# A change to a kernel

A Trainium2 kernel in Tile. Each change is traced through the code before it is run; then its result is given, and at the end why.

## The inputs

From the reference program:

~~~python
D_MODEL = 1024
BATCH = 1
SEQ = 512
DEPTH = 2
N_A = DEPTH // 2
N_B = DEPTH - N_A
PLE_DIM = 256
RWKV_HEAD = 64
RWKV_HEADS = D_MODEL // RWKV_HEAD
DECAY_LORA = 64
ICLR_LORA = 64
GN_EPS = 64e-5
DIFF_HEAD = 64
DIFF_HEADS = D_MODEL // (2 * DIFF_HEAD)
ROPE_DIMS = DIFF_HEAD // 4
ROPE_THETA = 500000.0
Q_BLOCK = 128
NORM_EPS = 1e-6
SUBLN_EPS = 1e-5
kernel_name = 'yoco_rwkv7_diffattn_sandwich_ple'
_drawn_inputs = setup_inputs
def setup_inputs(seed: int = 0) -> dict:
    key = jax.random.key(seed)
    ks = iter(jax.random.split(key, 32))
    D, f32 = D_MODEL, jnp.float32
    nrm = lambda shape, scale: jax.random.normal(next(ks), shape, f32) * scale
    gain = lambda shape: 1.0 + nrm(shape, 0.02)
    return {
        'x': nrm((BATCH, SEQ, D), 1.0),
        'p': nrm((DEPTH, BATCH, SEQ, PLE_DIM), 1.0),
        'norm_pre': gain((DEPTH, D)),
        'norm_post': gain((DEPTH, D)),
        'a_mu': jax.random.uniform(next(ks), (N_A, 6, D), f32),
        'a_w_in': nrm((N_A, 4, D, D), D ** -0.5),
        'a_w0': jax.random.uniform(next(ks), (N_A, D), f32, -6.0, 1.0),
        'a_w1': nrm((N_A, D, DECAY_LORA), D ** -0.5),
        'a_w2': nrm((N_A, DECAY_LORA, D), 0.1),
        'a_a0': nrm((N_A, D), 0.5),
        'a_a1': nrm((N_A, D, ICLR_LORA), D ** -0.5),
        'a_a2': nrm((N_A, ICLR_LORA, D), 0.5 * ICLR_LORA ** -0.5),
        'a_k_k': 1.0 + nrm((N_A, D), 0.1),
        'a_k_a': 1.0 + nrm((N_A, D), 0.1),
        'a_r_k': nrm((N_A, RWKV_HEADS, RWKV_HEAD), 0.1),
        'a_lnx_g': gain((N_A, D)),
        'a_lnx_b': nrm((N_A, D), 0.02),
        'a_w_out': nrm((N_A, D, D), D ** -0.5),
        'kv_norm': gain((D,)),
        'kv_w': nrm((D, 2 * D), D ** -0.5),
        'b_w_in': nrm((N_B, D, 2 * D), D ** -0.5),
        'b_lambda': nrm((N_B, 4, DIFF_HEAD), 0.1),
        'b_subln': gain((N_B, 2 * DIFF_HEAD)),
        'b_w_out': nrm((N_B, D, D), D ** -0.5),
        'ple_w': nrm((DEPTH, PLE_DIM, D), PLE_DIM ** -0.5),
        'ple_gate': nrm((DEPTH, D, D), D ** -0.5),
        'ple_norm': gain((DEPTH, D)),
    }
def setup_inputs(seed=0):
    import zlib
    import numpy as np
    out = dict(_drawn_inputs(seed))
    spreads = {}
    factors = {'norm_post': 3.214,
     'a_lnx_g': 3.786,
     'a_lnx_b': 3.379,
     'kv_norm': 3.918,
     'b_subln': 7.176,
     'ple_norm': 3.329}
    for name, (base, spread) in spreads.items():
        noise = np.random.default_rng([zlib.crc32(name.encode()), seed]).standard_normal(out[name].shape)
        drawn = base * np.exp(spread * noise) if base else spread * noise
        out[name] = jnp.asarray(drawn.astype(out[name].dtype))
    for name, factor in factors.items():
        out[name] = (out[name] * factor).astype(out[name].dtype)
    return out
~~~

## The kernel

This version passes the check below. Parts that the changes do not touch are left out, as marked.

~~~python
import math
from contextlib import ExitStack
import concourse.bass as bass
import concourse.tile as tile
from concourse import mybir
from concourse._compat import with_exitstack
F32 = mybir.dt.float32
F32R = mybir.dt.float32r
AF = mybir.ActivationFunctionType
ALU = mybir.AluOpType
AX = mybir.AxisListType
PSUM = bass.MemoryType.PSUM
P = 128
D = 1024
S = 512
NT = D // P
NB = S // P
CH = 64
NC = S // CH
HN = 64
PLE = 256
DECAY = math.exp(-0.5)
GN_EPS = 64e-5
# ... lines 24 to 28 left out
class Streams:
# ... lines 30 to 34 left out
    def add(self, gen, prio=5, t=0.0):
        x = [gen, t, t, next(gen, None), prio, (None, 0.0)]
        self.st.append(x)
        self.st.sort(key=lambda y: y[4])
        return x
    def settle(self, x):
        fresh = False
        while x[3] is not None and x[3][0] in ("set", "wait", "take", "free", "spawn"):
# ... lines 43 to 63 left out
    def run(self, until=None):
        while True:
            while any([self.settle(x) for x in list(self.st)]):
                pass
            self.st = [x for x in self.st if x[3] is not None]
            if not self.st or (until and all(x[3] is None for x in until)):
                return
            best = None
            for x in self.st:
                if x[3][0] not in ("wait", "take"):
                    eng = x[3][0].rstrip("!")
                    lat = 0.0 if x[5][0] == eng == "PE" else x[5][1]
                    t = max(x[1] + lat, self.clock.get(eng, 0.0))
                    if best is None or t < best[0]:
                        best = (t, x)
            assert best, [(x[0].__name__, x[3]) for x in self.st] + [(k_, len(v)) for k_, v in self.slots.items()]
            t, x = best
            step, weight = x[3]
            eng = step.rstrip("!")
            self.clock[eng] = t + weight
            lat = self.LATENCY.get(eng, 0.15)
            x[2] = max(x[2], t + weight + lat)
            if step == eng:
                x[1], x[5] = t + weight, (eng, lat)
            x[3] = next(x[0], None)
class Core:
    def __init__(self, tc, ctx):
        self.tc, self.nc = tc, tc.nc
        self.uid = 0
        self.const = ctx.enter_context(tc.tile_pool(name="const", bufs=1))
    def name(self, tag):
        self.uid += 1
        return f"{tag}_{self.uid}"
    def tile(self, pool, shape, tag, dt=F32, bufs=None):
        kw = {} if bufs is None else {"bufs": bufs}
        return pool.tile(shape, dt, name=self.name(tag), tag=tag, **kw)
def bc(ap, shape):
    return ap.to_broadcast(shape)
@with_exitstack
def yoco_kernel(ctx: ExitStack, tc: tile.TileContext, I, out, dbg=None):
    nc = tc.nc
    k = Core(tc, ctx)
    cp = k.const
    T = k.tile
# ... lines 108 to 114 stand in the diff
    ring = ctx.enter_context(pool("ring"))
    wlp = ctx.enter_context(pool("wl"))
    hp = ctx.enter_context(pool("hp"))
# ... lines 118 to 125 stand in the diff
        return T(ring, shape, "R", dt, bufs=N_R)
    def RAW(shape):
        return T(wlp, shape, "RAW", F32, bufs=N_RAW)
    def WL(shape, dt=F32R):
        return T(wlp, shape, "WL", dt, bufs=N_W)
    def WH(shape, dt=F32R):
        return T(wlp, shape, "WH", dt, bufs=N_WH)
    def HT(shape, dt=F32):
        return T(hp, shape, "H", dt, bufs=N_H)
    sc = Streams(dict(NBUF, R=N_R, RAW=N_RAW, H=N_H, WL=N_W, WH=N_WH))
    manual = tc.manual_schedule(engines={e.engine for e in (nc.tensor, nc.vector, nc.scalar, nc.gpsimd)})
    manual.__enter__()
    def cload(name, shape, p=cp, eng=None):
        t = T(p, shape, name)
        (eng or nc.sync).dma_start(t, I[name])
        return t
    vec = cload("vec", [P, NVEC, NT], eng=nc.gpsimd)
    ident = cload("ident", [P, P], eng=nc.gpsimd)
# ... lines 144 to 150 left out
    def rsqrt(pl, ssum, scale, eps, n, tag):
        m = T(pl, [P, n], tag + "m", bufs=4)
        r = T(pl, [P, n], tag + "r", bufs=4)
        yield "DVE", 0.1
        nc.vector.tensor_scalar(m, ssum, scale, eps, ALU.mult, ALU.add)
        yield "Pool", 0.35 + 0.15 * n
        nc.gpsimd.tensor_tensor(r, m, half[:, :n], ALU.pow)
        return r
    def mm3(ps, ah, al, bh, bl, first=True, last=True):
        nc.tensor.matmul(ps, ah, bh, start=first, stop=False)
        nc.tensor.matmul(ps, ah, bl, start=False, stop=False)
        nc.tensor.matmul(ps, al, bh, start=False, stop=last)
    W, wants = {}, []
    def want(key, src, shape, hi="R", eng="DVE", scale=None, after=None):
        wants.append((key, src, shape, hi, eng, scale, after))
    def w_load():
        for key, src, shape, _, _, _, after in wants:
            if after is not None:
                yield "wait", after
# ... lines 170 to 175 left out
        for key, _, shape, hp_, eng, scale, _ in wants:
# ... lines 177 to 184 left out
                (nc.vector if eng == "DVE" else nc.gpsimd).tensor_sub(lo, f, hi.bitcast(F32))
# ... lines 186 to 196 left out
    def want_t(key, src, halves, scale=None, after=None):
# ... lines 198 to 200 left out
    def want_f(key, src, eng="DVE"):
        for e in range(NT):
            want((key, e), src[e], [P, NT, P], "WH", eng)
    def dense_t(key, hf, act, evac, order=range(NB), ready=None, prio=1):
        for n, tb in enumerate(order):
# ... lines 206 to 222 left out
    def dense_f(key, act, ready, evac, prio=1):
        for e in range(NT):
            yield "wait", ("W", key, e)
            yield "take", "pd", 1
            wh, wl = W[key, e]
            ps = bank("pd")
            for d in range(NT):
                if e == 0:
                    yield "wait", ready + (d // 2,)
                yield "PE", 0.65
                mm3(ps, wh[:, d, :], wl[:, d, :], *act(d), d == 0, d == NT - 1)
            yield "free", "WL", 1
            yield "free", "WH", 1
            yield "spawn", evac(e, ps), prio
# ... lines 237 to 245 stand in the diff
        yield "DMA", 2.0
        nc.sync.dma_start(xt[tb], I["x"][tb])
        yield "take", "R", 1
        sq = R([P, D])
        ss = T(small, [P, 1], "ss")
        yield "ACT", 0.95
# ... lines 252 to 260 stand in the diff
            yield "take", "pw", 1
            ps = bank("pw")
            if d % 2 == 0:
                yield "take", "R", 2
                xh.append(R([P, 2, S]))
                dx.append(R([P, 2, S]))
            for tb in range(NB):
# ... lines 268 to 277 stand in the diff
        nc.scalar.activation(x_, ps, AF.Copy, scale=vcol(V_G, d))
        yield "free", "pw", 1
        yield "DVE", 0.7
        nc.vector.tensor_sub(y_[:, 1:], x_[:, 0 : S - 1], x_[:, 1:])
# ... lines 282 to 314 stand in the diff
        return h[:, d % 2, :], l[:, d % 2, :]
# ... lines 316 to 324 stand in the diff
        yield "DMA", 1.4
        nc.sync.dma_start(w1, I["w1a1"])
        yield "DVE", 1.1
        nc.vector.tensor_mul(
            m1.rearrange("p d (c e) -> p d c e", c=2),
            w1.rearrange("p d (c e) -> p d c e", c=2),
            bc(vec[:, V_MU + 4 : V_MU + 6, :].rearrange("p c d -> p d c").unsqueeze(3), [P, NT, 2, 64]),
        )
        yield "take", "pS", 1
        ps = bank("pS")
        for d in range(NT):
            yield "wait", ("xh", d)
            yield "PE", 1.71
            nc.tensor.matmul(ps, w1[:, d, :], xh[d // 2][:, d % 2, :], start=(d == 0), stop=False)
            nc.tensor.matmul(ps, m1[:, d, :], dx[d // 2][:, d % 2, :], start=False, stop=(d == NT - 1))
        yield "free", "R", 2
        yield "take", "H", 1
        t = HT([P, S])
        yield "ACT", 0.9
# ... lines 344 to 355 stand in the diff
        nc.sync.dma_start(raw, I["w2a2"])
        yield "ACT", 0.95
        nc.scalar.copy(h, raw)
        yield "Pool", 2.1
        nc.gpsimd.tensor_sub(l, raw, h.bitcast(F32))
        yield "free", "R", 1
        w2.append((h, l))
        yield "set", ("lora",)
    vmean = T(cp, [P, NB, 16], "vmean")
    def v_evac(hf, tb, ps, bank_="pd"):
        tv = ps.rearrange("p (h v) -> p h v", v=HN)
        sm = vmean[:, tb, 8 * hf : 8 * hf + 8]
        yield "DVE", 0.6
        nc.vector.tensor_reduce(sm, tv, AX.X, ALU.add)
# ... lines 370 to 381 left out
    def v_first():
# ... lines 383 to 385 left out
        ps = [bank(t) for t in tags]
        for d in range(NT):
            yield "wait", ("mix", "v", d // 2)
# ... lines 389 to 391 left out
            for tb in range(NB):
                yield "PE", 0.65
                mm3(ps[tb], *v_act(d, tb), wh[:, d % 2, :], wl[:, d % 2, :], d == 0, d == NT - 1)
            if d % 2 == 1:
                yield "free", "WL", 1
                yield "free", "R", 1
        for tb in range(NB):
            yield "spawn", v_evac(0, tb, ps[tb], tags[tb]), 1
# ... lines 400 to 416 stand in the diff
        yield "DVE", 0.4
        nc.vector.tensor_scalar(der[:, 0, :], vec[:, V_W0, :], 0.5, None, ALU.mult)
        nc.vector.tensor_scalar(der[:, 1, :], vec[:, V_A0, :], 0.5, None, ALU.mult)
        nc.vector.tensor_scalar(der[:, 2, :], vec[:, V_KA, :], 0.5, None, ALU.mult)
        nc.vector.tensor_scalar(der[:, 3, :], vec[:, V_KA, :], -0.5, 1.0, ALU.mult, ALU.add)
    def v4(ap):
        return ap.rearrange("p (a b j) -> p a b j", b=2, j=CH)
    def v2(ap):
        return ap.rearrange("p (a b) -> p a b", b=P)
    DA = {}
    def decay(i):
        esl = slice(i * P, (i + 1) * P)
        yield "take", "H", 4
        pf, pi, ta, sq = HT([P, NC, 65]), HT([P, NC, CH]), HT([P, S]), HT([P, S])
        DA[i] = (pf, pi, ta, sq)
        yield "take", "pA", 1
# ... lines 433 to 439 stand in the diff
        nc.scalar.activation(
            pf[:, :, 1:], psw.rearrange("p (c j) -> p c j", j=CH), AF.Tanh, scale=0.5, bias=der[:, 0, i : i + 1]
        )
        yield "free", "pA", 1
# ... lines 444 to 450 stand in the diff
        nc.scalar.activation(ta, psa, AF.Tanh, scale=0.5, bias=der[:, 1, i : i + 1])
        yield "free", "pA", 1
        fl = pf.rearrange("p c j -> p (c j)")
        yield "DVE", 0.65
        nc.vector.tensor_tensor_scan(fl, scanm, fl, 0.0, ALU.mult, ALU.add)
        yield "ACT", 0.5
        nc.scalar.activation(pi, pf[:, :, 1:], AF.Exp, scale=0.5 * DECAY)
        yield "ACT", 0.5
        nc.scalar.activation(pf, pf, AF.Exp, scale=-0.5 * DECAY)
        yield "DVE!", 0.08
        nc.vector.tensor_copy(pcall[:, :, i], pf[:, :, 64])
        yield "set", ("decay", i)
    def decays():
        yield "wait", ("lora",)
        for i in range(NT):
            yield from decay(i)
    def k_evac(i, pk):
# ... lines 468 to 473 left out
        A, B = ar[:, :, 1:3, :], bk[:, :, 1:3, :]
        A2, B2 = (t.rearrange("p a b j -> p a (b j)") for t in (A, B))
        yield "ACT!", 0.48
        nc.scalar.activation(sq, pk, AF.Square, scale=vcol(V_KK, i))
        yield "take", "pS", 1
        pn = bank("pS")
        yield "ACT", 0.48
        nc.scalar.activation(A, v4(pk), AF.Copy, scale=vcol(V_KK, i))
        yield "PE!", 0.3
        for tb in range(NB):
            nc.tensor.matmul(pn[:, 2 * tb : 2 * tb + 2], sq[:, tb * P : (tb + 1) * P], hsel, start=True, stop=True)
        yield "DVE", 0.6
        nc.vector.scalar_tensor_tensor(B2, v2(ta), 1.0, A2, ALU.add, ALU.mult)
        yield "DVE", 0.34
        nc.vector.tensor_scalar(ta, ta, der[:, 2, i : i + 1], der[:, 3, i : i + 1], ALU.mult, ALU.add)
# ... lines 489 to 501 stand in the diff
        yield "ACT!", 0.48
        nc.scalar.activation(cb, bc(c2.unsqueeze(3), [P, NB, 2, HN]), AF.Copy, scale=-1.0)
        piv = pi.rearrange("p (a b) j -> p a b j", b=2)
        pfv = pf.rearrange("p (a b) j -> p a b j", b=2)
        yield "DVE", 0.6
        nc.vector.scalar_tensor_tensor(
            B2, B2, 0.5, pi.rearrange("p (a b) j -> p a (b j)", b=2), ALU.mult, ALU.mult
        )
        yield "take", "pS", 1
        pcb = bank("pS")
        yield "PE!", 0.45
        for tb in range(NB):
            nc.tensor.transpose(pcb[:, tb * P : (tb + 1) * P], cb[:, tb], ident)
        yield "DVE", 0.6
# ... lines 516 to 529 stand in the diff
        nc.gpsimd.tensor_mul(rr, rr, pfv[:, :, :, 1:65])
        yield "free", "pS", 1
        yield "free", "H", 4
        yield "set", ("key", i)
    def k_proj():
        yield from dense_f("k", lambda d: mix_at("k", d), ("mix", "k"), k_evac)
        yield "free", "R", 8
    for tb in range(NB):
        sc.add(x_in(tb), 0)
    sc.add(derive(), 1)
    sc.add(x_norm(), 1)
    sc.add(lora(), 2)
    sc.add(mix(2, "v"), 2)
# ... lines 543 to 655 stand in the diff
        yield "DVE", 1.14
        nc.vector.transpose(nb, bc(na.rearrange("p h t -> p t h").unsqueeze(2), [P, 32, 2, 16]))
        yield "free", "H", 1
        xs, tmp = HT([P, 32, 16]), HT([P, 31, 16])
        yield "Pool!", 1.0
        nc.gpsimd.tensor_copy(xs, eye32)
        for s_ in range(31):
            m, w = 31 - s_, s_ // 2 + 1
            yield "DVE", 0.07 + 0.00105 * m * w
            nc.vector.tensor_mul(
                tmp[:, 0:m, 0:w], bc(xs[:, s_ : s_ + 1, 0:w], [P, m, w]), bc(nb[:, s_ + 1 : 32, s_ : s_ + 1], [P, m, w])
# ... lines 667 to 674 left out
        nc.vector.transpose(xr, bc(xs.unsqueeze(3), [P, 32, 16, 2]))
        yield "free", "H", 1
        yield "take", "H", 2
        x32, xT = HT([P, 16, 32]), HT([P, 16, 32])
        xv = x32.rearrange("p h t -> p t h")
        yield "DVE", 0.4
        nc.vector.tensor_scalar(xv, xr[:, :, 0, :], rowm[:, 0:1], None, ALU.mult)
        yield "DVE", 0.66
        nc.vector.scalar_tensor_tensor(xv, xr[:, :, 1, :], rowm[:, 1:2], xv, ALU.mult, ALU.add)
# ... lines 684 to 782 stand in the diff
            if c_ > 0:
                yield "PE", 0.86
                for ii in range(4):
                    nc.tensor.matmul(
                        pA[:, ii * P : (ii + 1) * P],
                        AR[4 * g + ii][:, cq, 2 * par : 2 * par + 2, :],
                        S_[:, ii, :],
                        start=(ii == 0),
                        stop=False,
                        skip_group_check=True,
                    )
            yield "PE", 0.86
            for n, (ii, hh) in enumerate(heads):
# ... lines 796 to 802 stand in the diff
                )
            yield "take", "H", 1
            gt = HT([P, 512])
            yield "Pool!", 0.5
            nc.gpsimd.memset(gt[Y], 0.0)
            yield "ACT", 0.48
            nc.scalar.copy(gt[U], pA[U])
# ... lines 810 to 820 stand in the diff
                pS = bank("pS")
                yield "PE", 0.86
                for ii in range(4):
# ... lines 824 to 830 stand in the diff
                pv = pS.rearrange("p (a b) -> p a b", b=P)
            yield "PE!", 0.86
            for n, (ii, hh) in enumerate(heads):
# ... lines 834 to 840 stand in the diff
                )
            if c_ < NC - 1:
                for hh in range(2):
                    hs = slice(hh * HN, hh * HN + HN)
                    sv, qv = S_[hs, :, hs], pv[hs, :, hs]
                    if c_ > 0:
                        yield "DVE!", 0.33
                        nc.vector.tensor_add(sv, sv, qv)
                        qv = sv
                    yield "DVE" if hh else "DVE!", 0.33
# ... lines 851 to 867 stand in the diff
            yield "wait", ("gate", 4 * g + e)
        gsl = slice(g * 512, g * 512 + 512)
        yield "take", "R", 1
        f = R([P, 2, S])
        w = f[:, 0]
        gt = f[:, 1].rearrange("p (a b) -> p a b", b=P)
        yield "DMA!", 0.7
        nc.sync.dma_start(w, vcD[cq, :, gsl])
        yield "DMA", 0.7
        nc.sync.dma_start(gt, gD[4 * g : 4 * g + 4, :, cq * P : (cq + 1) * P].rearrange("e p t -> p e t"))
        wg = w.rearrange("p (h v) -> p h v", v=HN)
        bb = bon[:, cq, 4 * g : 4 * g + 4, :].rearrange("p a b -> p (a b)").unsqueeze(2)
        yield "Pool", 1.0
# ... lines 881 to 885 left out
        yield "PE", 0.45
        for x in range(4):
            nc.tensor.transpose(pb_[:, x * P : (x + 1) * P], w[:, x * P : (x + 1) * P], ident)
# ... lines 889 to 894 left out
        yield "free", "pw", 1
        yield "Pool!", 1.0
        nc.gpsimd.tensor_mul(wf, wf, gt)
        yield "ACT", 0.8
# ... lines 899 to 915 stand in the diff
        pt = bank("pw")
# ... lines 917 to 922 stand in the diff
        yield "DVE", 0.6
        nc.vector.tensor_mul(flat(z), pt, f[:, 1])
        yield "free", "pw", 1
# ... lines 926 to 928 left out
        if cq not in zF:
            zF[cq] = None
            yield "take", "R", 2
            zF[cq] = [R([P, NT, P], F32R) for _ in range(2)]
            yield "set", ("zF", cq)
        yield "wait", ("zF", cq)
        hi, lo = (t[:, 4 * g : 4 * g + 4] for t in zF[cq])
        yield "ACT", 0.48
        nc.scalar.copy(hi, z)
# ... lines 938 to 965 stand in the diff
        for hf in range(2):
            want(("plw", l, hf), I["ple_w"][l, hf], ROW)
    want_ple(0)
    want_t("plg0", I["ple_gate0"], (0, 1))
    LAYER1 = [("kv", 0), ("kv", 2), ("b", 0), ("b", 2), ("kv", 1), ("kv", 3), ("b", 1), ("b", 3)]
    for key, hf in LAYER1:
        want_t(key, I["kv_w" if key == "kv" else "b_w_in"], (hf,), V_GKV if key == "kv" else V_G1)
    want_ple(1)
    want_t("out1", I["b_w_out"], (0, 1))
    want_t("plg1", I["ple_gate1"], (0, 1))
    sums = {(l, n): T(cp, [P, NB, 2], f"ss{l}{n}") for l in range(2) for n in ("y", "z")}
    gains, hs, hF, pe = {}, {}, {}, {}
# ... lines 978 to 998 left out
    def to_f(src):
        yield "take", "R", 2
        hi, lo = R([P, NT, P], F32R), R([P, NT, P], F32R)
        for g in range(2):
            yield "take", "pw", 1
            pt = bank("pw")
# ... lines 1005 to 1108 left out
    def f_act(parts, key=()):
# ... lines 1110 to 1124 left out
    def rope_evac(dst, key):
        def f(hf, tb, ps):
# ... lines 1127 to 1143 left out
            pt = bank("pw")
# ... lines 1145 to 1166 left out
        nc.scalar.activation(t, ps, AF.Tanh, scale=0.5)
# ... lines 1168 to 1173 left out
        for n, (key, hf) in enumerate(LAYER1):
# ... lines 1175 to 1203 left out
    def heads_(par):
        yield "wait", ("lam",)
        for hg, qb in units:
# ... lines 1207 to 1218 left out
            for x in (par, par + 2):
# ... lines 1220 to 1257 left out
                pt = bank("pw")
# ... lines 1259 to 1278 left out
    def unit_end(hg, qb):
# ... lines 1280 to 1304 left out
        pt = bank("pw")
# ... lines 1306 to 1315 left out
        yield "set", ("oF", hg, qb)
    def attn_done():
        for hg in range(2):
            for qb in range(NB):
                yield "wait", ("oF", hg, qb)
            yield "free", "R", 8
    def trunk():
        yield from layer_end(0, f_act(zF), z_ready, I["x"], 8)
        yield from layer1_proj()
        yield from layer_end(
            1, lambda d, tb: tuple(oF[d // 4, tb][:, n, d % 4, :] for n in range(2)),
            lambda tb: [("oF", hg, tb) for hg in range(2)], hD, 8,
        )
# ... lines 1329 to 1335 stand in the diff
    sind = cload("sind", [P, NB, 8], lp)
    cmask = cload("cmask", [P, S], lp)
    lq, lpq, le = T(lp, [P, 4, HN], "lq"), T(lp, [P, 2, HN], "lpq"), T(lp, [P, 2], "le")
    nlam, subl = T(lp, [P, 1], "nlam"), T(lp, [P, 1], "subl")
    sc.add(lam_(), 3)
    for par in range(2):
        sc.add(heads_(par), 4)
    sc.add(attn_done(), 0)
    def late():
        yield "wait", ("dense", "b", 3)
        yield "spawn", gain("post1"), 5
        yield "spawn", ple(1), 10
    sc.add(late(), 0)
# ... lines 1349 to 1351 left out
def _consts():
# ... lines 1353 to 1363 left out
    sc = np.ones((NC, 65), f)
# ... lines 1365 to 1369 left out
    hs = np.zeros((P, 2), f)
# ... lines 1371 to 1424 left out
def kernel(**inputs):
# ... lines 1426 to 1431 left out
    I = {
# ... lines 1433 to 1440 left out
~~~

## The check

Each version is built for the chip and then run in the instruction-level simulator with its race detector on. The run must end, and the outputs must be finite and agree with the reference within bounds. A version can fail by a data race, a semaphore race, a deadlock, NaN or inf, wrong values, a read of memory that it has not written, or a refusal by the build. The simulator fills memory that was never written with NaN and refuses most reads of bytes that still belong to an earlier tile. Tile gives a tile its slot at its first write; tiles of one tag take their slots in the order in which the code first writes them, while other ready work may be reordered; a deadlock over slots is found when the kernel is built.

## Change 1, to the kernel above

~~~diff
--- before.py
+++ after.py
@@ -108,7 +108,7 @@
     def pool(name, bufs=1, **kw):
         return tc.tile_pool(name=name, bufs=bufs, **kw)
     dram = ctx.enter_context(pool("dram", space=bass.MemoryType.DRAM))
-    N_R, N_RAW, N_W, N_WH, N_H = 33, 3, 5, 3, 8
+    N_R, N_RAW, N_W, N_WH, N_H = 30, 3, 5, 3, 11
     gD = dram.tile([NT, P, S], F32, name="gD")
     vcD = dram.tile([NB, P, D], F32, name="vcD")
     hD = dram.tile([NB, P, D], F32, name="hD")
@@ -118,8 +118,8 @@
     small = ctx.enter_context(pool("small", 4))
     pp = ctx.enter_context(pool("psum", space=PSUM))
     NBUF = {"pd": 2, "pw": 2, "pA": 2, "pS": 2}
-    pac = pool("pa", side="right")
-    pa = pac.__enter__()
+    axc = pool("ax", side="right")
+    ax = axc.__enter__()
     def bank(tag):
         return T(pp, [P, 512], tag, bufs=NBUF[tag])
     def R(shape, dt=F32):
@@ -237,9 +237,9 @@
         yield "set", ("dense", key)
     want_t("v", I["w_v"], (0, 1))
     want_f("r", I["w_r"], "Pool")
+    want_f("g", I["w_g"], "Pool")
     want_f("k", I["w_k"], "Pool")
-    want_f("g", I["w_g"])
-    xt, xh, dx, dg = [None] * NB, [], [], [None] * NB
+    xt, xh, dx, dg = [None] * NB, [], [], []
     def x_in(tb):
         yield "take", "R", 1
         xt[tb] = R([P, D])
@@ -252,9 +252,13 @@
         nc.scalar.activation(sq, xt[tb], AF.Square, accum_out=ss)
         yield "free", "R", 1
         r = yield from rsqrt(small, ss, 1.0 / D, EPS, 1, "rs")
-        dg[tb] = T(pa, [P, P], f"dg{tb}")
+        if tb == 0:
+            yield "take", "R", 1
+            dg.append(R([P, NB, P]))
+            yield "set", ("diag",)
+        yield "wait", ("diag",)
         yield "DVE", 0.15
-        nc.vector.tensor_scalar(dg[tb], ident, r, None, ALU.mult)
+        nc.vector.tensor_scalar(dg[0][:, tb], ident, r, None, ALU.mult)
         yield "set", ("dg", tb)
     def x_norm():
         for d in range(NT):
@@ -268,10 +272,10 @@
                 yield "wait", ("dg", tb)
                 yield "PE", 0.3
                 nc.tensor.matmul(
-                    ps[:, tb * P : (tb + 1) * P], xt[tb][:, d * P : (d + 1) * P], dg[tb], start=True, stop=True
+                    ps[:, tb * P : (tb + 1) * P], xt[tb][:, d * P : (d + 1) * P], dg[0][:, tb], start=True, stop=True
                 )
             yield "spawn", x_evac(d, ps), 0
-        yield "free", "R", 4
+        yield "free", "R", 5
     def x_evac(d, ps):
         x_, y_ = xh[d // 2][:, d % 2, :], dx[d // 2][:, d % 2, :]
         yield "ACT", 0.57
@@ -282,33 +286,30 @@
         nc.vector.tensor_scalar(y_[:, 0:1], x_[:, 0:1], -1.0, None, ALU.mult)
         yield "set", ("xh", d)
     mixes = {}
-    def mix(c, key, do_split=True, after=None):
+    def mix(c, key, after=None):
         mixes[key] = []
         for j in range(4):
             yield "wait", ("xh", 2 * j)
             yield "wait", ("xh", 2 * j + 1)
             if after is not None:
                 yield "wait", after
-            yield "take", "R", 1 + do_split
-            l = R([P, 2, S], F32R if do_split else F32)
-            h = R([P, 2, S], F32R) if do_split else None
+            yield "take", "R", 2
+            h, l = R([P, 2, S], F32R), R([P, 2, S], F32R)
             for u in range(2):
-                if do_split:
-                    yield "take", "H", 1
-                m = HT([P, S]) if do_split else l[:, u, :]
+                yield "take", "H", 1
+                m = HT([P, S])
                 yield "DVE", 0.6
                 nc.vector.scalar_tensor_tensor(
                     m, dx[j][:, u, :], vcol(V_MU + c, 2 * j + u), xh[j][:, u, :], ALU.mult, ALU.add
                 )
-                if do_split:
-                    yield "ACT", 0.48
-                    nc.scalar.copy(h[:, u, :], m)
-                    yield "DVE!", 0.6
-                    nc.vector.tensor_sub(l[:, u, :], m, h[:, u, :].bitcast(F32))
-                    yield "free", "H", 1
+                yield "ACT", 0.48
+                nc.scalar.copy(h[:, u, :], m)
+                yield "DVE!", 0.6
+                nc.vector.tensor_sub(l[:, u, :], m, h[:, u, :].bitcast(F32))
+                yield "free", "H", 1
             mixes[key].append((h, l))
             yield "set", ("mix", key, j)
-            if key == "g":
+            if key == "k":
                 yield "free", "R", 2
     def mix_at(key, d):
         h, l = mixes[key][d // 2]
@@ -316,9 +317,7 @@
     def then_free(gen, n):
         yield from gen
         yield "free", "R", n
-    lrh = T(pa, [P, S], "lrh", F32R)
-    lrl = T(pa, [P, S], "lrl", F32R)
-    w2 = []
+    w2, lr = [], []
     def lora():
         yield "take", "R", 2
         w1, m1 = R([P, NT, P]), R([P, NT, P])
@@ -344,12 +343,15 @@
         nc.scalar.activation(t[0:64], ps[0:64], AF.Tanh)
         nc.scalar.copy(t[64:P], ps[64:P])
         yield "free", "pS", 1
+        yield "take", "R", 1
+        lr_ = R([P, 2, S], F32R)
+        lr.extend((lr_[:, 0], lr_[:, 1]))
         yield "ACT", 0.48
-        nc.scalar.copy(lrh, t)
-        yield "DVE", 0.6
-        nc.vector.tensor_sub(lrl, t, lrh.bitcast(F32))
+        nc.scalar.copy(lr[0], t)
+        yield "DVE", 0.6
+        nc.vector.tensor_sub(lr[1], t, lr[0].bitcast(F32))
         yield "free", "H", 1
-        yield "wait", ("dense", "v", 1)
+        yield "wait", ("dense", "r")
         yield "take", "R", 3
         raw, l, h = R([P, D]), R([P, D], F32R), R([P, D], F32R)
         yield "DMA", 1.4
@@ -400,17 +402,34 @@
         yield from dense_t("v", 1, v_act, v_evac)
         yield "free", "R", 8
     AR, BK = [], []
+    def r_proj():
+        yield "wait", ("mix", "r", 3)
+        yield "take", "R", 8
+        yield "set", ("room",)
+        yield from dense_f("r", lambda d: mix_at("r", d), ("mix", "r"), r_evac)
+        yield "free", "R", 8
     def r_evac(e, ps):
-        yield "take", "R", 1
         ar = R([P, NB, 4, CH])
         AR.append(ar)
         yield "ACT", 0.5
         nc.scalar.copy(ar[:, :, 0:4:3, :], ps.rearrange("p (a b j) -> p a b j", b=2, j=CH))
         yield "free", "pd", 1
-    scanm = cload("scanm", [P, NC * 65], pa, nc.gpsimd)
-    hsel = cload("hsel", [P, 2], pa, nc.gpsimd)
-    rksel = cload("rksel", [P, NT, 2], pa, nc.gpsimd)
-    der = T(pa, [P, 4, NT], "der")
+    def g_evac(e, ps):
+        yield "take", "H", 1
+        th = HT([P, S])
+        yield "ACT", 0.52
+        nc.scalar.activation(th, ps, AF.Tanh, scale=0.5)
+        yield "DVE", 0.6
+        nc.vector.scalar_tensor_tensor(th, th, 1.0, ps, ALU.add, ALU.mult)
+        yield "free", "pd", 1
+        yield "DMA", 0.7
+        nc.sync.dma_start(gD[e], th)
+        yield "free", "H", 1
+        yield "set", ("gate", e)
+    scanm = cload("scanm", [P, NC * 65], ax, nc.gpsimd)
+    hsel = cload("hsel", [P, 2], ax, nc.gpsimd)
+    rksel = cload("rksel", [P, NT, 2], ax, nc.gpsimd)
+    der = T(ax, [P, 4, NT], "der")
     pcall = T(cp, [P, NC, NT], "pcall")
     bon = T(cp, [P, NB, NT, 2], "bon")
     def derive():
@@ -433,7 +452,7 @@
         psw = bank("pA")
         yield "PE", 0.65
         w2h, w2l = w2[0]
-        mm3(psw, w2h[0:64, esl], w2l[0:64, esl], lrh[0:64], lrl[0:64])
+        mm3(psw, w2h[0:64, esl], w2l[0:64, esl], lr[0][0:64], lr[1][0:64])
         yield "Pool!", 0.2
         nc.gpsimd.memset(pf[:, :, 0:1], 0.0)
         yield "ACT!", 0.5
@@ -444,7 +463,7 @@
         yield "take", "pA", 1
         psa = bank("pA")
         yield "PE", 0.65
-        mm3(psa, w2h[64:P, esl], w2l[64:P, esl], lrh[64:P], lrl[64:P])
+        mm3(psa, w2h[64:P, esl], w2l[64:P, esl], lr[0][64:P], lr[1][64:P])
         yield "DVE!", 0.4
         nc.vector.tensor_scalar(pf[:, :, 1:], pf[:, :, 1:], 1.0, None, ALU.add)
         yield "ACT", 0.48
@@ -489,13 +508,13 @@
         yield "DVE", 0.6
         nc.vector.tensor_mul(ta, ta, pk)
         yield "free", "pd", 1
-        c2 = T(pa, [P, NB, 2], "c2", bufs=2)
+        c2 = T(ax, [P, NB, 2], "c2", bufs=2)
         yield "DVE", 0.1
         nc.vector.tensor_scalar(c2, pn[:, 0 : 2 * NB].rearrange("p (a b) -> p a b", b=2), 1e-24, None, ALU.max)
         yield "DVE", 0.1
         nc.vector.reciprocal(c2, c2)
         yield "free", "pS", 1
-        cb = T(pa, [P, NB, 2, HN], "cb", bufs=2)
+        cb = T(ax, [P, NB, 2, HN], "cb", bufs=2)
         rr = ar[:, :, 0:4:3, :]
         yield "Pool!", 1.2
         nc.gpsimd.tensor_mul(v4(sq), rr, v4(ta))
@@ -516,14 +535,14 @@
         nc.vector.tensor_mul(bk[:, :, 0:4:3, :], v4(ta), piv)
         yield "DVE", 0.6
         nc.vector.tensor_mul(A, A, pfv[:, :, :, 0:64])
+        yield "DVE", 0.6
+        nc.vector.tensor_mul(A2, A2, v2(pcb))
+        yield "free", "pS", 1
         yield "take", "pS", 1
         pb = bank("pS")
-        yield "PE!", 0.3
+        yield "PE", 0.3
         for tb in range(NB):
             nc.tensor.matmul(pb[:, 2 * tb : 2 * tb + 2], sq[:, tb * P : (tb + 1) * P], rksel[:, i, :], start=True, stop=True)
-        yield "DVE", 0.6
-        nc.vector.tensor_mul(A2, A2, v2(pcb))
-        yield "free", "pS", 1
         yield "ACT!", 0.1
         nc.scalar.copy(bon[:, :, i, :], pb[:, 0 : 2 * NB].rearrange("p (a b) -> p a b", b=2))
         yield "Pool", 1.2
@@ -543,113 +562,120 @@
     sc.add(v_first(), 4)
     sc.add(w_load(), 3)
     sc.add(w_split(), 3)
-    sc.add(mix(0, "r", True, ("mix", "v", 3)), 5)
-    sc.add(then_free(dense_f("r", lambda d: mix_at("r", d), ("mix", "r"), r_evac), 8), 5)
-    sc.add(mix(1, "k", True, ("mix", "r", 3)), 6)
-    sc.add(mix(3, "g", False, ("mix", "k", 3)), 6)
-    sc.add(decays(), 3)
-    sc.add(k_proj(), 6)
+    sc.add(mix(0, "r", ("mix", "v", 3)), 5)
+    sc.add(r_proj(), 5)
+    sc.add(mix(3, "g", ("room",)), 6)
+    sc.add(then_free(dense_f("g", lambda d: mix_at("g", d), ("mix", "g"), g_evac), 8), 6)
+    sc.add(mix(1, "k", ("mix", "g", 3)), 7)
+    sc.add(decays(), 5)
+    sc.add(k_proj(), 7)
     def keys_done():
         for i in range(NT):
             yield "wait", ("key", i)
-        yield "free", "R", 2
+        yield "free", "R", 3
         yield "set", ("keys",)
-    def g_split():
-        for j in range(4):
-            yield "wait", ("mix", "g", j)
-            yield "take", "R", 2
-            h, l, m = R([P, 2, S], F32R), R([P, 2, S], F32R), mixes["g"][j][1]
-            yield "ACT", 0.95
-            nc.scalar.copy(h, m)
-            yield "DVE", 1.14
-            nc.vector.tensor_sub(l, m, h.bitcast(F32))
-            yield "free", "R", 1
-            mixes["g"][j] = (h, l)
-            yield "set", ("gsplit", j)
-    def g_evac(e, ps):
-        yield "take", "H", 1
-        th = HT([P, S])
-        yield "ACT", 0.52
-        nc.scalar.activation(th, ps, AF.Tanh, scale=0.5)
-        yield "DVE", 0.6
-        nc.vector.scalar_tensor_tensor(th, th, 1.0, ps, ALU.add, ALU.mult)
-        yield "free", "pd", 1
-        yield "DMA", 0.7
-        nc.sync.dma_start(gD[e], th)
-        yield "free", "H", 1
-        yield "set", ("gate", e)
-    sc.add(g_split(), 7)
-    sc.add(then_free(dense_f("g", lambda d: mix_at("g", d), ("gsplit",), g_evac, 2), 8), 8)
-    sc.run([sc.add(keys_done(), 0)])
-    pac.__exit__(None, None, None)
-    qc = pool("q", side="right")
-    qp = qc.__enter__()
-    cmk = cload("cmk", [P, 2, P], qp)
-    eye32 = cload("eye32", [P, 32, 16], qp)
-    rowm = cload("rowm", [P, 4], qp)
-    bdc, bdw = T(qp, [P, 16, HN], "bdc"), T(qp, [P, 16, HN], "bdw")
+    sc.add(keys_done(), 0)
+    cmk = cload("cmk", [P, 2, P], ax, nc.gpsimd)
+    eye32 = cload("eye32", [P, 32, 16], ax, nc.gpsimd)
+    rowm = cload("rowm", [P, 4], ax, nc.gpsimd)
+    bdc, bdw = T(ax, [P, 16, HN], "bdc"), T(ax, [P, 16, HN], "bdw")
     HALF = {0: (slice(64, P), slice(0, 64)), 1: (slice(0, 64), slice(64, P))}
     AOFF, ROFF = (64, 0), (0, 64)
-    G, NA, X, UV, YT = {}, {}, {}, {}, {}
+    G, N, X, UV, YT = {}, {}, {}, {}, {}
     heads = [(ii, hh) for ii in range(4) for hh in range(2)]
     quads = [slice(32 * q, 32 * q + 32) for q in range(4)]
-    def gram(cq):
-        for g in range(2):
-            yield "take", "R", 2
+    batches = [(0, 0), (0, 1), (1, 0), (1, 1)]
+    def keys_of(g):
+        for i in range(4 * g, 4 * g + 4):
+            yield "wait", ("key", i)
+    def lower(g, cp):
+        yield from keys_of(g)
+        yield "take", "R", 1
+        n_ = N[g, cp] = R([P, 16, HN])
+        yield "take", "pw", 2
+        ps = [bank("pw") for _ in range(2)]
+        yield "PE", 3.6
+        for u in range(2):
+            for ii in range(4):
+                for par in range(2):
+                    for hh in range(2):
+                        x = (4 * u + ii) * HN
+                        hs = slice(hh * 64, hh * 64 + 64)
+                        i = 4 * g + ii
+                        nc.tensor.matmul(
+                            ps[hh][HALF[par][0], x : x + HN],
+                            BK[i][hs, 2 * cp + u, 1 + par, :],
+                            AR[i][hs, 2 * cp + u, 1 + par, :],
+                            start=True,
+                            stop=True,
+                        )
+        for hh in range(2):
+            yield "DVE", 0.6
+            nc.vector.tensor_mul(
+                n_.rearrange("p (u h i) b -> p u h i b", u=2, h=2)[:, :, hh],
+                ps[hh].rearrange("p (u i b) -> p u i b", u=2, b=HN),
+                bc(cmk[:, 0, HN:].unsqueeze(1).unsqueeze(1), [P, 2, 4, HN]),
+            )
+            yield "free", "pw", 1
+        yield "set", ("N", g, cp)
+    def lowers(g):
+        for cp in range(2):
+            yield from lower(g, cp)
+    def gram(cq, g):
+        if cq >= 2:
+            yield "wait", ("rec", 2 * cq - 3, g)
+        yield "take", "R", 2
+        for hh in range(2):
+            G[cq, hh, g] = R([P, 4, 2, P])
+        for p2 in range(2):
+            pool_ = "pw" if (cq, g) == (0, 0) else "pd"
+            yield "take", pool_, 2
+            pg = [bank(pool_) for _ in range(2)]
+            yield "PE", 2.0
+            for ii in range(2):
+                i = 4 * g + 2 * p2 + ii
+                for par in range(2):
+                    x = (2 * ii + par) * P
+                    for hh in range(2):
+                        hs = slice(hh * 64, hh * 64 + 64)
+                        nc.tensor.matmul(
+                            pg[hh][:, x : x + P],
+                            BK[i][hs, cq, 2 * par : 2 * par + 2, :],
+                            AR[i][hs, cq, 2 * par : 2 * par + 2, :],
+                            start=True,
+                            stop=True,
+                        )
             for hh in range(2):
-                G[cq, hh, g] = R([P, 4, 2, P])
-            for p2 in range(2):
-                pool_ = ("pS", "pw", "pd", "pd")[cq]
-                yield "take", pool_, 2
-                pg = [bank(pool_) for _ in range(2)]
-                yield "PE", 2.0
-                for ii in range(2):
-                    i = 4 * g + 2 * p2 + ii
-                    for par in range(2):
-                        x = (2 * ii + par) * P
-                        for hh in range(2):
-                            hs = slice(hh * 64, hh * 64 + 64)
-                            nc.tensor.matmul(
-                                pg[hh][:, x : x + P],
-                                BK[i][hs, cq, 2 * par : 2 * par + 2, :],
-                                AR[i][hs, cq, 2 * par : 2 * par + 2, :],
-                                start=True,
-                                stop=True,
-                            )
-                for hh in range(2):
-                    yield "DVE", 0.6
-                    nc.vector.tensor_mul(
-                        G[cq, hh, g][:, 2 * p2 : 2 * p2 + 2].rearrange("p a b c -> p a (b c)"),
-                        pg[hh].rearrange("p (a b) -> p a b", b=2 * P),
-                        bc(cmk.rearrange("p a b -> p (a b)").unsqueeze(1), [P, 2, 2 * P]),
-                    )
-                    yield "free", pool_, 1
-        yield "take", "H", 1
-        na = NA[cq] = HT([P, 16, 32])
-        for g in range(2):
-            for hh in range(2):
-                yield "ACT", 0.8
-                for qd in range(4):
-                    r = quads[qd]
-                    par = 1 - qd // 2
-                    o = AOFF[par] + 32 * (qd % 2)
-                    nc.scalar.copy(na[r, 8 * hh + 4 * g : 8 * hh + 4 * g + 4, :], G[cq, hh, g][r, :, par, o : o + 32])
-        yield "set", ("gram", cq)
-    def grams():
+                yield "DVE", 0.6
+                nc.vector.tensor_mul(
+                    G[cq, hh, g][:, 2 * p2 : 2 * p2 + 2].rearrange("p a b c -> p a (b c)"),
+                    pg[hh].rearrange("p (a b) -> p a b", b=2 * P),
+                    bc(cmk.rearrange("p a b -> p (a b)").unsqueeze(1), [P, 2, 2 * P]),
+                )
+                yield "free", pool_, 1
+        yield "set", ("gram", cq, g)
+    def grams(g):
+        yield from keys_of(g)
         for cq in range(NB):
-            yield from gram(cq)
-    def inverse(cq):
-        if cq == 0:
+            yield from gram(cq, g)
+    def inverse(n):
+        g, cp = batches[n]
+        yield "wait", ("N", g, cp)
+        if n == 0:
             yield "Pool!", 2.0
             nc.gpsimd.memset(bdc, 0.0)
             nc.gpsimd.memset(bdw, 0.0)
-        if cq < 2:
-            yield "take", "RAW", 1
-            X[cq] = RAW([P, 16, HN])
-            yield "Pool!", 1.0
-            nc.gpsimd.memset(X[cq], 0.0)
-        yield "wait", ("gram", cq)
-        na = NA[cq]
+        xpool = "RAW" if g == 0 else "R"
+        yield "take", xpool, 1
+        Xc = X[g, cp] = (RAW if g == 0 else R)([P, 16, HN])
+        yield "Pool!", 1.0
+        nc.gpsimd.memset(Xc, 0.0)
+        n_ = N[g, cp]
+        yield "take", "H", 1
+        na = HT([P, 16, 32])
+        for q, r in enumerate(quads):
+            yield "ACT", 0.6
+            nc.scalar.copy(na[r], n_[r, :, 32 * (q % 2) : 32 * (q % 2) + 32])
         yield "take", "H", 2
         yield "take", "WH", 1
         nb = WH([P, 32, 32], F32)
@@ -684,99 +710,92 @@
         yield "free", "WH", 1
         fl = lambda t: t.rearrange("p a j -> p (a j)")
         pv_ = lambda ps, j: ps.rearrange("p (a j) -> p a j", j=j)
-        Xc = X[cq % 2]
         yield "DVE", 0.6
         nc.vector.transpose(fl(xT), fl(x32))
-        if cq > 0:
-            yield "wait", ("prep", cq - 1)
-        yield "ACT!", 1.6
-        for hh, g in ((0, 0), (0, 1), (1, 0), (1, 1)):
-            for par in range(2):
-                q = quads[2 - 2 * par]
-                o = AOFF[par] + 32
-                c0 = 32 * (1 - par)
-                nc.scalar.copy(
-                    bdc[q, 8 * hh + 4 * g : 8 * hh + 4 * g + 4, c0 : c0 + 32], G[cq, hh, g][q, :, par, o : o + 32]
-                )
+        if n > 0:
+            yield "wait", ("prep",) + batches[n - 1]
+        yield "ACT!", 1.2
+        for par in range(2):
+            q = quads[2 - 2 * par]
+            c0 = 32 * (1 - par)
+            nc.scalar.copy(bdc[q, :, c0 : c0 + 32], n_[q, :, 32:64])
         yield "take", "pw", 1
         ps = bank("pw")
         yield "PE", 3.4
         for hd in range(16):
             nc.tensor.matmul(ps[0:64, 32 * hd : 32 * hd + 32], bdc[:, hd, :], xT[:, hd, :], start=True, stop=True)
         yield "ACT", 1.0
-        for n in range(2):
-            nc.scalar.copy(bdw[quads[2 * n + 1], :, quads[n]], pv_(ps, 32)[quads[n]])
+        for j in range(2):
+            nc.scalar.copy(bdw[quads[2 * j + 1], :, quads[j]], pv_(ps, 32)[quads[j]])
         yield "free", "pw", 1
-        if cq >= 2:
-            for g in range(2):
-                yield "wait", ("rec", 2 * cq - 3, g)
+        yield "free", "R", 1
         yield "ACT!", 1.95
-        for n, q in enumerate(quads):
-            nc.scalar.copy(Xc[q, :, 32 * (n % 2) : 32 * (n % 2) + 32], x32[q])
+        for j, q in enumerate(quads):
+            nc.scalar.copy(Xc[q, :, 32 * (j % 2) : 32 * (j % 2) + 32], x32[q])
         yield "take", "pw", 1
         ps = bank("pw")
         yield "PE", 3.4
         for hd in range(16):
             nc.tensor.matmul(ps[0:64, 32 * hd : 32 * hd + 32], bdw[:, hd, :], x32[:, hd, :], start=True, stop=True)
         yield "ACT", 1.0
-        for n in range(2):
-            nc.scalar.copy(Xc[quads[2 * n], :, 32:64], pv_(ps, 32)[quads[n]])
+        for j in range(2):
+            nc.scalar.copy(Xc[quads[2 * j], :, 32:64], pv_(ps, 32)[quads[j]])
         yield "free", "pw", 1
         yield "free", "H", 2
-        yield "set", ("prep", cq)
+        yield "set", ("prep", g, cp)
     def bkt(i, cq, par):
         return BK[i][:, cq, 2 * par : 2 * par + 2, :].rearrange("p a j -> p (a j)")
-    def operands():
+    def operands(g):
+        gsl = slice(g * 512, g * 512 + 512)
+        for cp in range(2):
+            yield "wait", ("N", g, cp)
         for c_ in range(NC):
             cq, par = c_ // 2, c_ % 2
-            yield "wait", ("gram", cq)
+            yield "wait", ("gram", cq, g)
             if c_ > 1:
-                for g in range(2):
-                    yield "wait", ("rec", c_ - 2, g)
+                yield "wait", ("rec", c_ - 2, g)
             U, Y = HALF[par]
-            yield "take", "WL", 1
-            t = UV[c_] = WL([P, D], F32)
-            yield "DMA!", 0.7
-            nc.sync.dma_start(t[Y], vcD[cq, Y])
-            yield "Pool!", 0.9
+            if par == 0:
+                yield "take", "WL", 1
+                UV[cq, g] = WL([P, 2, S], F32)
+                yield "set", ("uv", cq, g)
+            t = UV[cq, g][:, par]
+            yield "DMA!", 0.5
+            nc.sync.dma_start(t[Y], vcD[cq, Y, gsl])
+            yield "Pool!", 0.5
             nc.gpsimd.memset(t[U], 0.0)
-            for g in range(2):
-                yield "take", "pw", 1
-                pt = bank("pw")
-                yield "PE", 0.45
-                for ii in range(4):
-                    nc.tensor.transpose(pt[:, ii * P : (ii + 1) * P], bkt(4 * g + ii, cq, par), ident)
-                yield "ACT", 0.8
-                for ii in range(4):
-                    nc.scalar.copy(bkt(4 * g + ii, cq, par), pt[:, ii * P : (ii + 1) * P])
-                yield "free", "pw", 1
-            yield "set", ("opnd", c_)
+            yield "take", "pw", 1
+            pt = bank("pw")
+            yield "PE", 0.55
+            for ii in range(4):
+                nc.tensor.transpose(pt[:, ii * P : (ii + 1) * P], bkt(4 * g + ii, cq, par), ident)
+            yield "ACT", 0.7
+            for ii in range(4):
+                nc.scalar.copy(bkt(4 * g + ii, cq, par), pt[:, ii * P : (ii + 1) * P])
+            yield "free", "pw", 1
+            yield "set", ("opnd", c_, g)
     S_all = []
-    uv_use = {}
     def recur(g):
         if g == 0:
             yield "take", "WH", 1
             S_all.append(WH([P, 2, 4, P], F32))
-        yield "wait", ("opnd", 0)
+            yield "set", ("state",)
+        yield "wait", ("state",)
         S_ = S_all[0][:, g]
         yield "Pool", 0.5
         nc.gpsimd.memset(S_, 0.0)
-        gsl = slice(g * 512, g * 512 + 512)
         def cols(ii, hh, off=0):
             a = off + ii * P + hh * HN
             return slice(a, a + HN)
         for c_ in range(NC):
             cq, par = c_ // 2, c_ % 2
+            if c_ % 4 == 0:
+                yield "wait", ("prep", g, cq // 2)
+            yield "wait", ("opnd", c_, g)
             if par == 0:
-                yield "wait", ("prep", cq)
-            yield "wait", ("opnd", c_)
-            if cq not in YT:
-                YT[cq] = None
-                yield "take", "R", 1
-                YT[cq] = R([P, D])
-                yield "set", ("yt", cq)
-            yield "wait", ("yt", cq)
-            yT, uv = YT[cq], UV[c_]
+                yield "take", "H", 1
+                YT[cq, g] = HT([P, S])
+            yT, uv = YT[cq, g], UV[cq, g][:, par]
             U, Y = HALF[par]
             yield "take", "pA", 1
             pA = bank("pA")
@@ -796,7 +815,7 @@
                 nc.tensor.matmul(
                     pA[U, cols(ii, hh)],
                     G[cq, hh, g][:, ii, par, AOFF[par] : AOFF[par] + HN],
-                    uv[:, cols(ii, hh, g * 512)],
+                    uv[:, cols(ii, hh)],
                     start=(c_ == 0 and n == 0),
                     stop=True,
                     skip_group_check=True,
@@ -810,11 +829,11 @@
             yield "PE", 0.86
             for ii, hh in heads:
                 nc.tensor.matmul(
-                    pA[U, cols(ii, hh)], X[cq % 2][:, 8 * hh + 4 * g + ii, :], gt[:, cols(ii, hh)],
+                    pA[U, cols(ii, hh)], X[g, cq // 2][:, 8 * (cq % 2) + 4 * hh + ii, :], gt[:, cols(ii, hh)],
                     start=True, stop=True, skip_group_check=True,
                 )
             yield "ACT", 0.48
-            nc.scalar.copy(uv[U, gsl], pA[U])
+            nc.scalar.copy(uv[U], pA[U])
             yield "free", "H", 1
             if c_ < NC - 1:
                 yield "take", "pS", 1
@@ -824,7 +843,7 @@
                     nc.tensor.matmul(
                         pS[:, ii * P : (ii + 1) * P],
                         bkt(4 * g + ii, cq, par),
-                        uv[:, g * 512 + ii * P : g * 512 + (ii + 1) * P],
+                        uv[:, ii * P : (ii + 1) * P],
                         start=True,
                         stop=True,
                     )
@@ -834,7 +853,7 @@
                 nc.tensor.matmul(
                     pA[Y, cols(ii, hh)],
                     G[cq, hh, g][:, ii, par, ROFF[par] : ROFF[par] + HN],
-                    uv[:, cols(ii, hh, g * 512)],
+                    uv[:, cols(ii, hh)],
                     start=(c_ == 0 and n == 0),
                     stop=True,
                     skip_group_check=True,
@@ -851,17 +870,15 @@
                     nc.vector.tensor_mul(sv, qv, bc(pcall[hs, c_, 4 * g : 4 * g + 4].unsqueeze(2), [HN, 4, HN]))
                 yield "free", "pS", 1
             yield "ACT!", 0.48
-            nc.scalar.copy(yT[Y, gsl], pA[Y])
+            nc.scalar.copy(yT[Y], pA[Y])
             yield "free", "pA", 1
-            uv_use[c_] = uv_use.get(c_, 0) + 1
-            if uv_use[c_] == 2:
+            if par == 1:
                 yield "free", "WL", 1
-            if par == 1:
                 yield "free", "R", 2
-                if cq >= 2 and g == 1:
-                    yield "free", "RAW", 1
+            if c_ % 4 == 3:
+                yield "free", "RAW" if g == 0 else "R", 1
             yield "set", ("rec", c_, g)
-    fin, zF = {}, {}
+    zF = {}
     def finish(cq, g):
         yield "wait", ("rec", 2 * cq, g)
         for e in range(4):
@@ -899,17 +916,17 @@
         for x in range(4):
             nc.scalar.activation(gt[:, x], gt[:, x], AF.Copy, scale=vcol(V_LG, 4 * g + x))
         yield "wait", ("rec", 2 * cq + 1, g)
-        y = YT[cq][:, gsl]
+        y = YT[cq, g]
         yg = y.rearrange("p (h v) -> p h v", v=HN)
         yield "take", "H", 1
         sq = HT([P, 8, HN])
         yield "ACT", 0.52
         nc.scalar.activation(sq, yg, AF.Square)
-        s2 = T(qp, [P, 8], "gvar", bufs=4)
+        s2 = T(ax, [P, 8], "gvar", bufs=4)
         yield "DVE", 0.6
         nc.vector.tensor_reduce(s2, sq, AX.X, ALU.add)
         yield "free", "H", 1
-        rs = yield from rsqrt(qp, s2, 1.0 / HN, GN_EPS, 8, "grs")
+        rs = yield from rsqrt(ax, s2, 1.0 / HN, GN_EPS, 8, "grs")
         yield "DVE", 0.6
         nc.vector.tensor_mul(yg, yg, bc(rs.unsqueeze(2), [P, 8, HN]))
         yield "take", "pw", 1
@@ -917,6 +934,7 @@
         yield "PE", 0.45
         for x in range(4):
             nc.tensor.transpose(pt[:, x * P : (x + 1) * P], y[:, x * P : (x + 1) * P], ident)
+        yield "free", "H", 1
         yield "take", "H", 1
         z = HT([P, 4, P])
         flat = lambda t: t.rearrange("p a b -> p (a b)")
@@ -938,28 +956,26 @@
         yield "DVE", 0.6
         nc.vector.tensor_sub(lo, z, hi.bitcast(F32))
         yield "free", "H", 1
-        fin[cq] = fin.get(cq, 0) + 1
-        if fin[cq] == 2:
-            yield "free", "R", 1
         yield "set", ("z", cq, g)
     def mix_done():
         for g in range(2):
             yield "wait", ("rec", NC - 1, g)
-        yield "free", "R", 2 * NT
+            yield "free", "R", NT
         yield "free", "WH", 1
         for cq in range(NB):
             for g in range(2):
                 yield "wait", ("z", cq, g)
-    for cq in range(NB):
-        for g in range(2):
-            sc.add(finish(cq, g), 2)
-        sc.add(inverse(cq), 2)
     for g in range(2):
-        sc.add(recur(g), 1)
-    sc.add(operands(), 2)
-    sc.add(grams(), 4)
+        for cq in range(NB):
+            sc.add(finish(cq, g), 3)
+        sc.add(recur(g), 2)
+        sc.add(operands(g), 3)
+        sc.add(grams(g), 4)
+        sc.add(lowers(g), 3)
+    for n in range(4):
+        sc.add(inverse(n), 3)
     ROW = [P, 2, S]
-    last_uv = ("yt", NB - 1)
+    last_uv = ("uv", NB - 1, 1)
     want_t("out0", I["a_w_out"], (0, 1), after=last_uv)
     def want_ple(l):
         want(("pT", l), I["pT"][l], ROW)
@@ -1329,7 +1345,7 @@
     sc.add(gain("post0"), 3)
     sc.add(trunk(), 9)
     sc.run([sc.add(mix_done(), 0)])
-    qc.__exit__(None, None, None)
+    axc.__exit__(None, None, None)
     lpc = pool("lp", side="right")
     lp = lpc.__enter__()
     cosd = cload("cosd", [P, NB, 16], lp)
~~~

### Trace

1. Hunks in order.
- `N_R` 33→30, `N_H` 8→11.
- Pools `pa` and `q` merge into `ax`.
- Weight order becomes r, g, k.
- `dg` becomes one R tile `[P, NB, P]`; `x_norm` frees 5.
- `mix` always splits; the `xh`/`dx` frees move to key "k".
- `lrh`/`lrl` become one R tile; `w2` waits on `("dense","r")`.
- `r_proj` takes 8 R ahead; `g_evac` moves up.
- `k_evac` frees `pcb` before taking `pb`.
- The first `sc.run` and `g_split` go; `keys_done` frees 3.
- New `lower` (banks "pw", tile `N`); `gram`, `inverse`, `operands` become per-g.
- `recur` and `finish` use `UV[cq,g]` (WL), `YT[cq,g]` (H), `X[g,cp]`.
- `mix_done`, priorities and `last_uv` change.

2. SBUF. R drops 3×4096 = 12288 B. The largest H tile is `[P, NC, 65]` fp32, 2080 B, so H grows 6240 B. `ax` holds scanm 2080, cb 4096, cmk 1024, eye32 2048, bdc and bdw 8192, plus about 700 B of small tiles: about 18100 B. Old `pa` held 2048+4096+2080+4096 plus about 300, about 12600 B. Net: −12288+6240+5500 ≈ −550 B, so the peak does not rise. New tiles fit their tags: `dg` 2048, `lr_` 4096, `N` 4096, `UV` 4096, `YT` 2048.

3. `dg`. Stream tb=0 appends it and sets `("diag",)`; the others wait on that. `x_norm` waits `("dg", tb)` before reading `dg[0][:, tb]`. The free of 5 is four `xt` plus `dg`.

4. R counts up to the keys. Can the takes block in a cycle?
- v stage: xh/dx 8, v mix 8, `lr_` 1, r mix 8 = 25, plus the v weight halves (count left out; the loop frees four per half) = 29.
- `r_proj` takes 8 once the v mix is freed: 8+1+8+8 = 25.
- Mix g reaches 29 and stalls; the printed `dense_f` takes only "pd", ends, and 8 are freed.
- Then xh/dx 8, lr 1, AR 8, g 8 = 25; `lora` takes 3 and returns 1; mix k takes 2 and frees 2 per j. Peak 30.
- After dense g: 1+2+8+8 = 19. `keys_done` frees 3 = `lr_`, `h`, `l`.
`gain` and `trunk` now start at time zero; their takes are left out.

5. R during the keys. The BK take is in lines left out; `mix_done` frees NT = 8 per g, which fits 4 AR plus 4 BK. After key 3, `lowers(0)` holds 2 and `gram(0,0)` holds 2. `k_proj` ends after e=7, which needs a "pd" bank, so `k_evac(5)` must reach its `"free", "pd"`: 19+6+2+2 = 29 ≤ 30. `gram(1,0)` asks for 2 more only after `gram(0,0)`, which queues behind two `lower` calls for "pw". If it won that race, `inverse(0)` still returns one R. By this count, which leaves out `gain`'s take, the margin is one slot.

6. H. `decays` can hold 8, leaving 3. `inverse` holds `na` plus 2, which is 3. Two inverses could each hold part and wait, but every `k_evac` that ends returns 4, and by step 5 those keep moving. `recur` takes `gt` while holding one "pA"; `decay` takes "pA" while holding H. During the keys only `recur(0)` runs, so the second "pA" bank serves `decay`.

7. WH, RAW, WL. `recur(0)` has no wait before `"take", "WH", 1`, so the state tile is taken and memset at the start, and `dense_f` runs on 2 WH slots, one needed at a time. After k no later weight takes WH, so `nb` finds a slot. `X[0,·]` holds two RAW, freed at c_=3 and 7. `UV` is taken at par=0 and freed at par=1; cq=1 is taken after `rec 0`, so at most two per g, four of five WL.

8. `lower`, indices. In `gram` the B block is index 1 for par=0 (rows 64:128) and index 2 for par=1 (rows 0:64): index `1 + par`, rows `HALF[par][0]`, as `lower` uses. x = (4u+ii)·64 runs 0, 64, …, 448; both par values fill all 128 partitions, so the whole bank is written before the `tensor_mul`. The Trainium skill, "PSUM — Partial Sum Buffer", states that different row tiles must not write one bank at the same time; hh=0 goes to `ps[0]` and hh=1 to `ps[1]`, two live tiles. Each matmul is `start=True, stop=True`, and the same page says the first flag clears bits and leaves data, so earlier columns survive. The multiply has one PSUM input on VectorE, which is legal.

9. Mask. Rows 64:128 use `cmk[64:128,0,64:]` as before. Rows 0:64 formerly used `cmk[0:64,1,0:64]` and now use `cmk[0:64,0,64:]`, the k×A mask of par=0. The contents of `cmk` are left out.

10. Head index. `n_` is laid out 8u+4hh+ii with u = cq%2; `recur` reads `X[g, cq // 2][:, 8 * (cq % 2) + 4 * hh + ii]`. For cq=3, hh=1, ii=2 both give 14 in `X[g,1]`. `na` takes columns 32·(q%2) and `bdc` columns 32:64, the old offsets minus AOFF. Agreement holds.

11. In-place transpose of BK. Could `operands` overwrite `bkt` before it is read? It waits `("N", g, cp)` for both cp and `("gram", cq, g)`, the two readers of the untransposed form. Closed by those waits.

12. First writes.
- `Xc` is memset whole in every batch.
- `bdc`/`bdw` are zeroed at n=0; later batches write after `("prep",) + batches[n - 1]`.
- `UV[:, par]` gets rows Y by DMA and rows U by memset before `("opnd", c_, g)`.
- `YT` gets rows 0:64 at par=0 and 64:128 at par=1; `finish` reads after `("rec", 2*cq+1, g)`.
- `cmk`, `eye32`, `rowm` are loaded before any stream runs.

13. Waits lost with the removed `sc.run`. `keys_of(g)` guards `lower` and `grams`; `pcall` and `bon` columns 4g..4g+3 are written before `("key", i)`; `finish` waits on `("gate", …)`. The `vcD` read follows the v evacuations, spawned before `r_proj` could take its 8. The dropped `rec` wait in `inverse` guarded reuse of `X[cq % 2]`, and no X is reused now.

14. "pS". With `pcb` freed first, `k_evac` holds one bank at a time, so sharing with `recur` forms no cycle. `pb` still reads `sq` after the Pool write.

15. Late R. `zF` grows by 2 per cq from g=0 while g=1 holds G, N and X. Each pair of `recur` steps returns 2 and `rec 7` of g=0 returns 8. The layer-1 takes against 30 slots are left out.

16. No certain fault appears in the printed lines. The possible ones, in order met: a slot cycle over R or H during the keys, shortage of R in layer 1, a mask mismatch. The riskiest new access is the in-place BK transpose beside `lower`, closed by `yield "wait", ("N", g, cp)`. The forecast is a pass, with deadlock at build the likeliest alternative.

Verdict before the run: it passes the check (chance of passing: 62 in 100).

### Result

The version passed the check.

## Why change 1 passed

A near version failed with a data race:

~~~text
PsumBankConflict: PSUM bank conflict (core 0): PE WRITE(pw_335_1674) and the earlier PE WRITE(pw_335_1674) both use PSUM bank 0, partitions 64-95, and nothing orders them: the earlier instruction is PE instruction #844 and engine PE is only synchronized with PE instructions through #807. PSUM collision: two Tensor Engine matmuls from different row tiles (stationary operands at SBUF partitions 0 and 64, tiling mode 64x64) write the same PSUM bank quadrant (partitions 64-127 and 64-127) without ordering. The PE array runs different row tiles of one tiling mode concurrently; on trn2 this is NRT error 1004 (PSUM_COLLISION) at 4 or more fp32 columns per matmul and silently wrong sums at 1-2 colum [cut]
~~~

From that version to this one:

~~~diff
--- before.py
+++ after.py
@@ -593,24 +593,27 @@
         yield "take", "R", 1
         n_ = N[g, cp] = R([P, 16, HN])
+        yield "take", "pw", 2
+        ps = [bank("pw") for _ in range(2)]
+        yield "PE", 3.6
         for u in range(2):
-            cq = 2 * cp + u
-            yield "take", "pw", 1
-            ps = bank("pw")
-            yield "PE", 1.9
             for ii in range(4):
                 for par in range(2):
                     for hh in range(2):
-                        x = (4 * hh + ii) * HN
+                        x = (4 * u + ii) * HN
                         hs = slice(hh * 64, hh * 64 + 64)
                         i = 4 * g + ii
                         nc.tensor.matmul(
-                            ps[HALF[par][0], x : x + HN], BK[i][hs, cq, 1 + par, :], AR[i][hs, cq, 1 + par, :],
-                            start=True, stop=True,
+                            ps[hh][HALF[par][0], x : x + HN],
+                            BK[i][hs, 2 * cp + u, 1 + par, :],
+                            AR[i][hs, 2 * cp + u, 1 + par, :],
+                            start=True,
+                            stop=True,
                         )
+        for hh in range(2):
             yield "DVE", 0.6
             nc.vector.tensor_mul(
-                n_[:, 8 * u : 8 * u + 8, :],
-                ps.rearrange("p (a b) -> p a b", b=HN),
-                bc(cmk[:, 0, HN:].unsqueeze(1), [P, 8, HN]),
+                n_.rearrange("p (u h i) b -> p u h i b", u=2, h=2)[:, :, hh],
+                ps[hh].rearrange("p (u i b) -> p u i b", u=2, b=HN),
+                bc(cmk[:, 0, HN:].unsqueeze(1).unsqueeze(1), [P, 2, 4, HN]),
             )
             yield "free", "pw", 1
~~~

The most fragile place is the new `lower`. Its matmuls use 64-row stationary operands `BK[i][hs, …]` with `hs = slice(hh * 64, hh * 64 + 64)`, so hh=0 and hh=1 are different row tiles, and both write partitions `HALF[par][0]`. The rule is in the Trainium skill, "PSUM — Partial Sum Buffer": different row tiles may not write one bank at the same time, and software must keep them apart.

The line that keeps it is `ps = [bank("pw") for _ in range(2)]`, with output `ps[hh][HALF[par][0], …]`. Each row tile gets its own live tile, hence its own bank. Within a bank the blocks start at column `x = (4 * u + ii) * HN`, 0 to 448.

The near version took one `ps = bank("pw")` per `u` and separated hh by column only, `x = (4 * hh + ii) * HN`. For ii=0, par=0 the two hh matmuls follow each other into partitions 64:128, columns 0:64 and 256:320 of one bank. The message reports two PE writes to `pw_335_1674`, stationary operands at partitions 0 and 64, output partitions 64-127: likely such a pair. Message and skill page both go by the bank quadrant, not by the column, and both give error 1004 for blocks this wide. `gram` is protected the same way, by `pg[hh]`. A chip run of this version: not run.

The trace in hindsight. The forecast was right. Step 8 decided it: "hh=0 goes to `ps[0]` and hh=1 to `ps[1]`, two live tiles", the very lines the near version lacked. Step 16 ranked the BK transpose as riskiest instead.

Step 7's "one needed at a time" fits the printed `dense_f`, which frees one WH per e, but it was not shown in full: three weights r, g, k of 8 tiles each pass through the two WH slots left of three, and the split's takes are left out. The pass bears it out.

Steps 4, 5, 9, 13 and 15 rested on left-out lines: v weight halves, the BK take, `cmk`'s contents, `v_evac`'s `vcD` write, layer-1 takes. The pass settles these: no slot deadlock at the build with 30 R and 11 H, and in the simulator the mask matches.

To carry over. Where new matmuls use 64-row stationary operands starting at partitions 0 and 64, check that each row tile writes its own PSUM tile; separate columns of one bank do not keep them apart.
